# A change to a kernel

A Trainium2 kernel in raw Bass. Each change is traced through the code before it is run; then its result is given, and at the end why.

## The inputs

From the reference program:

~~~python
D_MODEL = 1024
BATCH = 1
SEQ = 1024
DEPTH = 1
MEM_LEN = 256
HEAD_DIM = 64
SWA_HEADS = 8
SWA_KV_HEADS = 2
WINDOW = 128
BLOCK = 128
N_BUCKETS = 32
MAX_DISTANCE = 128
GLA_HEADS = 4
GLA_DK = 32
GLA_DV = 64
GLA_RANK = 16
GLA_TAU = 16.0
GLA_CHUNK = 32
MEM_HEADS = 4
D_FF = 2816
EPS = 1e-6
SWA_Q_W = SWA_HEADS * HEAD_DIM
SWA_KV_W = SWA_KV_HEADS * HEAD_DIM
GLA_QK_W = GLA_HEADS * GLA_DK
GLA_V_W = GLA_HEADS * GLA_DV
MEM_Q_W = MEM_HEADS * HEAD_DIM
MIX_W = SWA_Q_W + GLA_V_W + MEM_Q_W
IN_SIZES = (SWA_Q_W, SWA_KV_W, SWA_KV_W, GLA_QK_W, GLA_QK_W, GLA_V_W, GLA_V_W, GLA_RANK, MEM_Q_W)
IN_W = SWA_Q_W + 2 * SWA_KV_W + 2 * GLA_QK_W + 2 * GLA_V_W + GLA_RANK + MEM_Q_W
kernel_name = "hymba_swa_sink_gla_memxattn_macaron"
_drawn_inputs = setup_inputs
def setup_inputs(seed: int = 0) -> dict:
    key = jax.random.key(seed)
    ks = jax.random.split(key, 24)
    L, D = DEPTH, D_MODEL
    return {
        "x": _normal(ks[0], (BATCH, SEQ, D), 1.0),
        "mem": _normal(ks[1], (BATCH, MEM_LEN, D), 1.0),
        "ffn1_norm": _gain(ks[2], (L, D)),
        "ffn1_w_gate": _normal(ks[3], (L, D, D_FF), D ** -0.5),
        "ffn1_w_up": _normal(ks[4], (L, D, D_FF), D ** -0.5),
        "ffn1_w_down": _normal(ks[5], (L, D_FF, D), D_FF ** -0.5),
        "mix_norm": _gain(ks[6], (L, D)),
        "mem_norm": _gain(ks[7], (L, D)),
        "w_in": _normal(ks[8], (L, D, IN_W), D ** -0.5),
        "w_mem_kv": _normal(ks[9], (L, D, 2 * MEM_Q_W), D ** -0.5),
        "swa_q_norm": _gain(ks[10], (L, HEAD_DIM)),
        "swa_k_norm": _gain(ks[11], (L, HEAD_DIM)),
        "swa_sinks": _normal(ks[12], (L, SWA_HEADS), 0.5),
        "rel_bias": _normal(ks[13], (N_BUCKETS, SWA_HEADS), 0.2),
        "gla_w_gate_up": _normal(ks[14], (L, GLA_RANK, GLA_QK_W), GLA_RANK ** -0.5),
        "gla_b_gate": _normal(ks[15], (L, GLA_QK_W), 0.01),
        "gla_out_norm": _gain(ks[16], (L, GLA_DV)),
        "mem_q_norm": _gain(ks[17], (L, HEAD_DIM)),
        "mem_k_norm": _gain(ks[18], (L, HEAD_DIM)),
        "w_out": _normal(ks[19], (L, MIX_W, D), MIX_W ** -0.5),
        "ffn2_norm": _gain(ks[20], (L, D)),
        "ffn2_w_gate": _normal(ks[21], (L, D, D_FF), D ** -0.5),
        "ffn2_w_up": _normal(ks[22], (L, D, D_FF), D ** -0.5),
        "ffn2_w_down": _normal(ks[23], (L, D_FF, D), D_FF ** -0.5),
    }
def setup_inputs(seed=0):
    import zlib
    import numpy as np
    out = dict(_drawn_inputs(seed))
    spreads = {}
    factors = {'mem_norm': 8.0,
     'swa_q_norm': 8.0,
     'swa_k_norm': 8.0,
     'swa_sinks': 64.0,
     'rel_bias': 13.095,
     'gla_b_gate': 43.909,
     'gla_out_norm': 11.306,
     'mem_q_norm': 8.0,
     'mem_k_norm': 8.0,
     'ffn2_norm': 3.103}
    for name, (base, spread) in spreads.items():
        noise = np.random.default_rng([zlib.crc32(name.encode()), seed]).standard_normal(out[name].shape)
        drawn = base * np.exp(spread * noise) if base else spread * noise
        out[name] = __import__('jax').numpy.asarray(drawn.astype(out[name].dtype))
    for name, factor in factors.items():
        out[name] = (out[name] * factor).astype(out[name].dtype)
    return out
~~~

## The kernel

This version passes the check below. Parts that the changes do not touch are left out, as marked.

~~~python
from contextlib import ExitStack
import itertools
import numpy as np
import concourse.bass as bass
from concourse import mybir
F32 = mybir.dt.float32
F32R = mybir.dt.float32r
U8 = mybir.dt.uint8
ALU = mybir.AluOpType
ACT = mybir.ActivationFunctionType
AX = mybir.AxisListType
P = 128
D = 1024
T = 1024
KT = D // P
HALF = 512
NHALF = T // HALF
# ... lines 18 to 20 left out
KB = 1024
EPS = 1e-6
MEM = 256
NB = T // P
HEAD = 64
# ... lines 26 to 32 left out
LEVELS = 8
SPLITS = LEVELS - 1
# ... lines 35 to 50 left out
def build(nc, x_in, mem_in, w_gate1, w_up1, w_down1, w_proj, w_mem, w_out, w_gate2, w_up2, w_down2, gains_in,
# ... lines 52 to 54 left out
    with ctx:
        sb = lambda name, shape, dt=F32: ctx.enter_context(nc.sbuf_tensor(name, shape, dt))
        sem = lambda name: ctx.enter_context(nc.semaphore(name))
# ... lines 58 to 60 left out
        ident = sb("ident", [P, P])
# ... lines 62 to 64 left out
        eps = sb("eps", [P, 1])
# ... lines 66 to 73 left out
        masks = sb("masks", [P, SPLITS, HEAD], U8)
        rstd_tok = sb("rstd_tok", [P, KT + 2])
        places = itertools.count()
        def place(at, *tensors):
            skip = [(f"skip{next(places)}", [P, at // 4], F32)] if at else []
            return phase(*skip, *tensors)[len(skip):]
        xT, hT_hi, hT_lo = place(0, ("xT", [P, KT, T], F32), ("hT_hi", [P, KT, T], F32R), ("hT_lo", [P, KT, T], F32R))
        qg, kg = zip(*[place((48 + 32 * i) * KB, (f"qg{i}", [P, SPLITS, P], F32), (f"kg{i}", [P, SPLITS, P], F32))
# ... lines 82 to 88 stand in the diff
        act_dram = nc.dram_tensor("act_dram", (len(PARTS) * PAIRS * P, HALF), F32, kind="Internal").ap()
        x_dram = nc.dram_tensor("x_dram", (D, T), F32, kind="Internal").ap()
        his, los, raws = ({}, {}), ({}, {}), ({}, {})
        for f, order in enumerate((PARTS, PARTS[4::-1] + PARTS[5:])):
            for c, r in enumerate(order):
                his[f][r], los[f][r] = place((32 + 16 * c) * KB, (f"hi{r}_{f}", [P, KK, HALF], F32R),
                                             (f"lo{r}_{f}", [P, KK, HALF], F32R))
                raws[f][r] = place((40 + 16 * c) * KB, (f"raw{r}_{f}", [P, KK, HALF], F32))[0]
            los[f]["B22"] = place(24 * KB, (f"loB22_head{f}", [P, KK, HALF], F32R))[0]
            his[f]["B12"], los[f]["B12"] = his[f][("T4", "T2")[f]], his[f]["T3"]
        raws[1]["T1"] = place(112 * KB, ("rawT1_first", [P, KK, HALF], F32))[0]
        ring8 = place(196 * KB, ("ring8", [P, 2, HALF], F32R))[0]
        ring, w_raw = place(144 * KB, ("ring", [P, RING, 2, HALF], F32R), ("w_raw", [P, 2, 4, HALF], F32))
        ring_raw = place(144 * KB, ("ring_raw", [P, RING, 2, HALF], F32))[0]
        down_raw = place(144 * KB, ("down_raw", [P, DOWN_RING, 2, HALF], F32))[0]
        down_ring = place(144 * KB, ("down_ring", [P, DOWN_RING, 2, HALF], F32R))[0]
        wd = [dict(zip(("11", "21", "22", "12"), place(32 * KB, *[(f"wd{q}", [P, PAIRS, HALF], F32)
                                                                  for q in ("11", "21", "22", "12")]))),
              dict(zip(("22", "21", "11"), place(46 * KB, *[(f"wd{q}_mirrored", [P, PAIRS, HALF], F32)
                                                            for q in ("22", "21", "11")])))]
        wd12_mirrored = (place(32 * KB, ("wd12_low", [P, 7, HALF], F32))[0],
                         place(112 * KB, ("wd12_high", [P, PAIRS - 7, HALF], F32))[0])
        G11, U11, act11 = place(188 * KB, ("G11", [P, HALF], F32), ("U11", [P, HALF], F32), ("act11", [P, HALF], F32))
        (G12, U12, G22, U22, G21, act22, act21, act12, actT1, actT2, actT3, actT4) = place(0, *[
            (n, [P, HALF], F32) for n in ("G12", "U12", "G22", "U22", "G21", "act22", "act21", "act12",
                                          "actT1", "actT2", "actT3", "actT4")])
        squares = {0: place(128 * KB, ("squares0", [P, KT, HALF], F32))[0],
                   1: place(80 * KB, ("squares1", [P, KT, HALF], F32))[0]}
        rel_bias, bucket_of = place(188 * KB, ("rel_bias", [N_BUCKETS + 1, SWA_HEADS], F32),
                                    ("bucket_of", [N_BUCKETS + 1, ROW], F32))
        bias_row = place(194 * KB, ("bias_row", [SWA_HEADS, ROW], F32))[0]
        masks_f, spans_raw = place(120 * KB, ("masks_f", [P, LEVELS, P], F32), ("spans_raw", [P, LEVELS, P], F32))
        memT, memT_hi, memT_lo = place(96 * KB, ("memT", [P, KT, MEM], F32), ("memT_hi", [P, KT, MEM], F32R),
                                       ("memT_lo", [P, KT, MEM], F32R))
        qT, mqT = place(96 * KB, ("qT", [P, 4, T], F32), ("mqT", [P, 2, T], F32))
        kT, mkT, mv, vg, gqk, log_a, ggT = place(
            144 * KB, ("kT", [P, T], F32), ("mkT", [P, 2, MEM], F32), ("mv", [P, 2, 2 * P], F32),
            ("vg", [P, NB, 3 * P], F32), ("gqk", [P, 2, T], F32), ("log_a", [P, NB, P], F32), ("ggT", [P, 2, T], F32))
        p_hi, p_lo = place(120 * KB, ("p_hi", [P, 3, D], F32R), ("p_lo", [P, 3, D], F32R))
        w_rank = place(176 * KB, ("w_rank", [P, KT, RANK_ROWS], F32))[0]
        p_raw = place(184 * KB, ("p_raw", [P, 3, D], F32))[0]
        (PT1, spans, Pg1, A_T0, A_T1, decays, edges, k_hat_tok, state, span_end, chunk_decay, row_max, shift, sink_shift,
         sink_exp, row_sum, row_inv) = place(
            120 * KB,
            ("PT1", [P, 2, HALF], F32), ("spans", [P, SPLITS + 1, P], F32), ("Pg1", [P, 4, 2 * P], F32),
            ("A_T0", [P, GLA_HEADS, P], F32), ("A_T1", [P, GLA_HEADS, P], F32),
            ("decays", [P, SPLITS + 2, P], F32), ("edges", [P, 2, 2, P], F32), ("k_hat_tok", [P, P], F32),
            ("state", [P, GLA_DV], F32), ("span_end", [P, NB], F32), ("chunk_decay", [P, NB], F32),
            ("row_max", [P, 8], F32), ("shift", [P, 12], F32), ("sink_shift", [P, 8], F32),
            ("sink_exp", [P, 8], F32), ("row_sum", [P, 12], F32), ("row_inv", [P, 12], F32))
        A_T = (A_T0, A_T1)
        square_hi = place(180 * KB, ("square_hi", [P, 2, HALF], F32R))[0]
        square_lo = place(196 * KB, ("square_lo", [P, 2, HALF], F32R))[0]
        bias, Pg0 = place(184 * KB, ("bias", [P, SWA_HEADS, 2 * P], F32), ("Pg0", [P, 4, 2 * P], F32))
        P_of = [Pg0[:], Pg1[:], rstd[:].rearrange("p (h k) -> p h k", h=4)]
        PT = (glu, PT1, glu)
        ps = ctx.enter_context(nc.psum_tensor("ps", [P, 8, HALF], F32))
# ... lines 146 to 158 left out
        (tok_summed, proj_ready, proj_taken, mem_hi_ready, mem_lo_ready, mem_split, mem_summed, mem_rooted, mem_normed, gate_ready,
         gate_biased, gate_min, gate_log, gate_summed, pool_product, diag_summed, diag_taken, head_squared, head_summed,
         head_rooted, head_normed, out_gate_tanh, out_gate_ready, out_added, gla_gated, gla_hi_ready, gla_lo_ready, state_cleared,
         head_inverted) = [sem(n) for n in (
            "tok_summed proj_ready proj_taken mem_hi_ready mem_lo_ready mem_split mem_summed mem_rooted mem_normed gate_ready "
# ... lines 164 to 166 left out
        scored, probs_ready, inverted, scaled, turned, pt_ready, values_done, shifted, sums_ready = [sem(n) for n in (
            "scored probs_ready inverted scaled turned pt_ready values_done shifted sums_ready").split()]
        (biased, swa_hi_ready, swa_lo_ready, mem_y_hi_ready, mem_y_lo_ready, spans_landed, span_summed, decay_ready, q_gated,
         k_gated, edge_ready, diag_set, level_ready, level_taken, k_hat_turned, k_hat_copied, kv_ready, state_ready,
         state_spread, o_ready, o_copied) = [sem(n) for n in (
            "biased swa_hi_ready swa_lo_ready mem_y_hi_ready mem_y_lo_ready spans_landed span_summed decay_ready q_gated "
# ... lines 173 to 205 left out
        def upper(t, l):
            s = P >> (l + 1)
            return t.rearrange("p (a u c) -> p a u c", u=2, c=s)[:, :, 1, :]
# ... lines 209 to 211 left out
        def wait(eng, s, value):
            if isinstance(value, int) and value <= 0:
                return
            eng.wait_ge(s, value)
# ... lines 216 to 253 left out
        def x_in_place(dve, f, h, m):
            if f == 0:
                dve.wait_ge(x_landed[4 * h + m // 2], 16)
            else:
                dve.wait_ge(out_added, out_count(2 * m + h))
                dve.wait_ge(proj_ready, NG + 1 if h == 0 and m < KK else NG + 2 * KT)
# ... lines 260 to 374 left out
        def head_gated(dve, f, h, a, at, out_):
# ... lines 376 to 381 left out
            nc.vector.tensor_tensor(out_[:], ps[:, pair_bank(h, a, 1), :], at[:], ALU.mult).then_inc(acted, 1)
# ... lines 383 to 510 left out
        def ffn_scalar(act, f):
# ... lines 512 to 545 left out
            def op(i, s, last):
                to = ahead(i, s, last)
# ... lines 548 to 595 left out
        def ffn_vector(dve, f):
# ... lines 597 to 602 left out
            def gated(i, out_, u, g, n_added, n_silu, name, n_t):
# ... lines 604 to 610 left out
                nc.vector.tensor_tensor(out_[:], u, g[:], ALU.mult).then_inc(acted, 1)
# ... lines 612 to 627 left out
            def op(i, s, last):
                to = ahead(i, s, last)
# ... lines 630 to 767 left out
        def down_add(dve, f, p, n, mh, h, bank, j):
# ... lines 769 to 779 left out
            nc.vector.scalar_tensor_tensor(out=dst, in0=ps[:, bank + j, :], scalar=0.5, in1=dst,
                                           op0=ALU.mult, op1=ALU.add).then_inc(down_added, 1)
# ... lines 782 to 816 left out
        def down_vector(dve, f):
# ... lines 818 to 820 left out
            for q in range(DOWN_STEPS):
                if f == 0 and q == 40:
                    dve.wait_ge(masks_landed, 16)
                    for l in range(SPLITS):
                        nc.vector.tensor_copy(masks[:, l, :].rearrange("p (a c) -> p a c", c=P >> (l + 1)),
                                              upper(masks_f[:, l, :], l)).then_inc(masks_ready, 1)
# ... lines 827 to 869 left out
        def down_sync(sp, f):
# ... lines 871 to 891 left out
            for k in range(17, 2 * DOWN_STEPS, 2):
# ... lines 893 to 899 left out
                if f == 0 and k in (91, 97, 103):
                    sp.wait_ge(masks_ready, SPLITS)
                    sp.wait_ge(bias_stored, 16)
                    unit_sync(sp, (k - 91) // 6)
        def spans_pool(pool):
# ... lines 905 to 910 left out
            pool.wait_ge(span_built, SPLITS)
            for l in range(SPLITS):
                c = P >> (l + 1)
                mid = lower(at, l)[:, :, c - 1:c].to_broadcast([P, HEAD // c, c])
                nc.gpsimd.tensor_tensor(upper(spans_raw[:, l, :], l), upper(at, l), mid, ALU.subtract).then_inc(span_built, 1)
                nc.gpsimd.tensor_tensor(lower(spans_raw[:, l, :], l), mid, lower(at, l), ALU.subtract).then_inc(span_built, 1)
            pool.wait_ge(span_built, 3 * SPLITS)
# ... lines 918 to 939 left out
        def norm_root(act, n, halves=range(NHALF)):
            for h in halves:
                bank = ps[:, BANK_NORM + h, :]
                act.wait_ge(norm_summed, NHALF * n + h + 1)
                nc.scalar.activation(bank, bank, ACT.Sqrt, bias=eps[:, 0:1], scale=1.0 / D).then_inc(norm_rooted, 1)
# ... lines 945 to 983 left out
        def norm_vector(dve, n, m, h):
            dve.wait_ge(h_hi_ready, split_count(n, m, h))
            dve.wait_ge(op_ready, Base(0).down_op + 2 * 6 * PAIRS)
            nc.vector.scalar_tensor_tensor(out=part(hT_lo, m, h), in0=part(xT, m, h), scalar=gains[:, n, m:m + 1],
                                           in1=part(hT_hi, m, h).bitcast(F32), op0=ALU.mult,
                                           op1=ALU.subtract).then_inc(h_ready, 1)
        def norm_pool(pool, n):
            started = set()
            for m, h in square_steps(n):
# ... lines 993 to 999 left out
                if h not in started:
                    started.add(h)
                    nc.gpsimd.tensor_scalar(acc, glu[:, c % 2, :], 1.0, 1.0, ALU.mult, ALU.mult).then_inc(sumsq_added, 1)
# ... lines 1003 to 1019 left out
        def unit_scalar(act, u):
            s = u % 3
            act.wait_ge(p_landed[s], 16 * (u // 3 + 1))
            if u < 3:
                act.wait_ge(masks_ready, SPLITS)
                act.wait_ge(spans_stored, 16)
            if u == NPROJ:
                act.wait_ge(span_summed, NB)
            if u == NPROJ + 1:
                act.wait_ge(turned, unit_count(1, NB - 1))
            if u == NPROJ + 2:
                act.wait_ge(values_done, unit_count(1, NB - 1))
            wait(act, proj_ready, unit_free(u))
# ... lines 1033 to 1038 stand in the diff
            nc.vector.tensor_tensor(w_rank[:], p_raw[:, s, :].rearrange("p (k c) -> p k c", c=P)[:, :, 0:RANK_ROWS],
                                    gains[:, 1, :].unsqueeze(2).to_broadcast([P, KT, RANK_ROWS]), ALU.mult
                                    ).then_inc(p_ready, 1)
        def unit_vector(dve, u, engine=None):
            s = u % 3
            dve.wait_ge(p_hi_ready, u + 1 - (u > RANK_UNIT))
# ... lines 1045 to 1052 left out
        for n in PROJ[3:]:
            if n == "mv0":
                groups += [("mv", 0), ("mv", 1)]
# ... lines 1056 to 1061 left out
        gi = {g: i for i, g in enumerate(groups)}
        NG = len(groups)
        def units_of(name):
            return {"v": [0, 1, 2], "mv": [6, 7]}.get(name) or [PROJ.index(name)]
# ... lines 1066 to 1073 left out
        for m in range(KT):
            last_group[NPROJ + m] = NG + max(out_count(2 * m), out_count(2 * m + 1))
        normed = [("mk0", 0), ("mk1", 0)] + [(n, h) for n in ("k", "q0", "q1", "q2", "q3", "mq0", "mq1")
                                             for h in range(NHALF)]
        def normed_at(i):
            n, h = normed[i]
            cols = slice(h * HALF, (h + 1) * HALF)
            if n[:2] == "mk":
                return mkT[:, int(n[2]), :], head_gains[:, 3:4]
            if n[:2] == "mq":
                return mqT[:, int(n[2]), cols], head_gains[:, 2:3]
# ... lines 1085 to 1087 left out
        def width(i):
            return MEM if normed[i][0][:2] == "mk" else HALF
# ... lines 1090 to 1117 left out
        def head_root(act, i, w):
            act.wait_ge(head_summed, i + 1)
            nc.scalar.activation(head_bank(i, w), head_bank(i, w), ACT.Sqrt, bias=eps[:, 0:1],
                                 scale=1.0 / HEAD).then_inc(head_rooted, 1)
        def head_norm(dve, i, at, gain, w):
# ... lines 1123 to 1126 left out
            nc.vector.scalar_tensor_tensor(out=at, in0=at, scalar=gain, in1=bank, op0=ALU.mult, op1=ALU.mult
                                           ).then_inc(head_normed, 1)
        DELAY = 2
        def proj_bank(i):
            return i % 4 if i < NG - 2 else 6 + i - (NG - 2)
# ... lines 1132 to 1147 left out
        def proj_tensor(pe):
            for i, (n, h) in enumerate(groups):
# ... lines 1150 to 1154 left out
                wait(pe, proj_taken, i - 3)
                if i == NG - 2:
                    pe.wait_ge(diag_taken, 1)
                if i == NG - 1:
                    spans_of(pe, 0)
                    pe.wait_ge(proj_taken, NG - 2)
# ... lines 1161 to 1163 left out
                if n in ("mv", "mk0", "mk1"):
# ... lines 1165 to 1167 left out
                for k in range(0 if n == "glr" else KT):
                    kc = slice(k * P, (k + 1) * P)
                    if n == "v":
                        pe.wait_ge(h_ready, split_count(1, k, h // 4))
                        tok = slice(h * P, (h + 1) * P)
                        mm = split_product(nc, ps[:, i % 4, 0:3 * P], hT_hi[:, k, tok], hT_lo[:, k, tok],
                                           p_hi[:, 0:3, kc], p_lo[:, 0:3, kc], k == 0, k == KT - 1)
                    elif n == "mv":
                        tok = slice(h * P, (h + 1) * P)
                        mm = split_product(nc, ps[:, i % 4, 0:2 * P], memT_hi[:, k, tok], memT_lo[:, k, tok],
                                           p_hi[:, 0:2, kc], p_lo[:, 0:2, kc], k == 0, k == KT - 1)
                    elif n in ("mk0", "mk1"):
                        s = us[0] % 3
                        mm = split_product(nc, ps[:, i % 4, 0:MEM], p_hi[:, s, kc], p_lo[:, s, kc],
                                           memT_hi[:, k, :], memT_lo[:, k, :], k == 0, k == KT - 1)
                    else:
                        s = us[0] % 3
# ... lines 1185 to 1190 stand in the diff
                    pe.wait_ge(down_added, Base(1).evict)
                    for t in range(NB):
                        mm = nc.tensor.matmul(ps[:, 5, t:t + 1], rstd[:, t * P:(t + 1) * P], ones[:, 0:1],
                                              start=True, stop=True)
                    mm.then_inc(tok_summed, 1)
                    norm_sum(pe, 1)
                if i == NB - 1:
# ... lines 1198 to 1202 left out
                    nc.tensor.matmul(ps[:, 4, 0:MEM], ones[:, :], memT[:, 0, :], start=True, stop=True
                                     ).then_inc(mem_summed, 1)
                small = delayed(i)
                if small and small[0] == "gate":
                    g = small[1]
                    pe.wait_ge(proj_taken, gi[("glr", g)] + 1)
# ... lines 1209 to 1218 left out
                if i == gi[("k", 1)]:
                    pe.wait_ge(gains_scaled, 4)
                    pe.wait_ge(pool_product, 1)
                    for t in range(NB):
                        mm = nc.tensor.matmul(ps[:, 6, t * GLA_HEADS:(t + 1) * GLA_HEADS], ggT[:, 0, blk(t)], head_of[:, :],
# ... lines 1224 to 1236 left out
        def mem_split_vector(dve):
            for k in range(KT):
                dve.wait_ge(mem_hi_ready, k + 1)
                nc.vector.scalar_tensor_tensor(out=memT_lo[:, k, :], in0=memT[:, k, :], scalar=mem_gain[:, k:k + 1],
                                               in1=memT_hi[:, k, :].bitcast(F32), op0=ALU.mult,
                                               op1=ALU.subtract).then_inc(mem_lo_ready, 1)
        def proj_scalar(act):
            mem_split_scalar(act)
            act.wait_ge(tok_summed, 1)
            nc.scalar.activation(ps[:, 5, 0:KT], ps[:, 5, 0:KT], ACT.Sqrt, bias=eps[:, 0:1],
# ... lines 1247 to 1251 left out
            for i, (n, h) in enumerate(groups):
                for u in prefetch.get(i, []):
                    unit_scalar(act, u)
                if i == NB - 1:
                    act.wait_ge(mem_summed, 1)
                    nc.scalar.activation(ps[:, 5, KT:KT + 2], ps[:, 5, KT:KT + 2], ACT.Sqrt, bias=eps[:, 0:1],
                                         scale=1.0 / D).then_inc(mem_rooted, 1)
                    nc.scalar.activation(ps[:, 4, 0:MEM], ps[:, 4, 0:MEM], ACT.Sqrt, bias=eps[:, 0:1],
                                         scale=1.0 / D).then_inc(mem_rooted, 1)
                small = delayed(i)
                if small and small[0] == "gate":
# ... lines 1263 to 1267 left out
                    nc.scalar.activation(bank, bank, ACT.Exp, scale=-1.0).then_inc(gate_log, 1)
# ... lines 1269 to 1272 left out
                if (n, h) in normed:
                    j = normed.index((n, h))
                    act.wait_ge(proj_taken, i + 1)
# ... lines 1276 to 1278 left out
        def proj_vector(dve):
            mem_split_vector(dve)
            dve.wait_ge(mem_rooted, 1)
            nc.vector.reciprocal(rstd_tok[:, 0:KT], ps[:, 5, 0:KT]).then_inc(mem_normed, 1)
            dve.wait_ge(mem_normed, 1)
            for i, (n, h) in enumerate(groups):
                if i == 3:
                    norm_recip(dve, 1)
                if i == NB:
                    dve.wait_ge(mem_rooted, 3)
                    nc.vector.reciprocal(rstd_tok[:, KT:KT + 2], ps[:, 5, KT:KT + 2]).then_inc(mem_normed, 1)
                    nc.vector.reciprocal(memT[:, 0, :], ps[:, 4, 0:MEM]).then_inc(mem_normed, 1)
                    dve.wait_ge(mem_normed, 3)
                for u in prefetch.get(i, []):
                    unit_vector(dve, u)
                if i == RANK_AT:
                    rank_weights(dve)
                if i == NG - 1:
# ... lines 1297 to 1304 stand in the diff
                if n == "v":
                    ins = nc.vector.tensor_scalar(vg[:, h, :], bank[:, 0:3 * P], rstd_tok[:, h:h + 1], None, ALU.mult)
                elif n == "mv":
                    ins = nc.vector.tensor_scalar(mv[:, h, :], bank[:, 0:2 * P], rstd_tok[:, KT + h:KT + h + 1], None,
                                                  ALU.mult)
                elif n in ("mk0", "mk1"):
                    ins = nc.vector.tensor_tensor(mkT[:, int(n[2]), :], bank[:, 0:MEM], memT[:, 0, :], ALU.mult)
                elif n == "gq":
                    ins = nc.vector.scalar_tensor_tensor(out=gqk[:, 0, cols], in0=bank, scalar=float(GLA_DK) ** -0.5,
                                                         in1=rstd[:, cols], op0=ALU.mult, op1=ALU.mult)
                elif n == "glr":
                    ins = nc.vector.tensor_tensor(glu[:, h, :], bank, rstd[:, cols], ALU.mult)
                else:
                    at = {"gk": lambda: gqk[:, 1, cols], "k": lambda: kT[:, cols],
                          "g": lambda: ggT[:, int(n[2]), cols], "m": lambda: mqT[:, int(n[2]), cols],
                          "q": lambda: qT[:, int(n[1]), cols]}
                    dst = at[n if n in at else n[0]]()
                    ins = nc.vector.tensor_tensor(dst, bank, rstd[:, cols], ALU.mult)
                ins.then_inc(proj_taken, 1)
                small = delayed(i)
                if small and small[0] == "gate":
# ... lines 1326 to 1329 left out
                    nc.vector.tensor_tensor(of, of, gate_bias[:].unsqueeze(1).to_broadcast([P, 4, P]), ALU.add
# ... lines 1331 to 1339 left out
                if i == gi[("q0", 0)]:
# ... lines 1341 to 1346 left out
        def blk(n):
            return slice(n * P, (n + 1) * P)
        def band(n):
            return slice(P, 2 * P) if n == 0 else slice(0, 2 * P)
        def key_tiles(n, u):
            return (1,) if n == 0 and u < 2 else (0, 1)
        SCORE_BANK = (0, 2, 0)
        TURN_BANK = (2, 4, 4)
        VALUE_BANK, O_BANK, LEVEL_BANK, SPAN_BANK = 6, 7, 4, 2
        def swa_head(c):
            return 4 * (c // 2 % 2) + 2 * (c // 4) + c % 2
        def unit_count(u, n):
            return 3 * n + u + 1
        def probs_count(u, n):
# ... lines 1361 to 1368 stand in the diff
            if u == 0:
                wait(pe, probs_ready, probs_count(2, n - 1))
            elif n:
                pe.wait_ge(decay_ready, 4 * n + 4)
            keys = slice(n * P - P + band(n).start, n * P + P)
            for jj in range(2):
                for g in range(2):
                    r = slice(g * HEAD, (g + 1) * HEAD)
                    at = slice(jj * 2 * P + band(n).start, (jj + 1) * 2 * P)
                    mm = nc.tensor.matmul(ps[:, score_bank(u, n) + g, at], qT[r, 2 * u + jj, blk(n)], kT[r, keys],
                                          start=True, stop=True)
            mm.then_inc(scored, 1)
        def spans_of(pe, n):
            wait(pe, pt_ready, unit_count(0, n - 1))
# ... lines 1383 to 1389 left out
        def bias_max(dve, u, n):
            dve.wait_ge(scored, unit_count(u, n))
            wait(dve, turned, unit_count(u, n - 1))
            for i in range(4):
                c = 4 * u + i
                s = ps[:, score_bank(u, n) + i // 2, (i % 2) * 2 * P + band(n).start:(i % 2 + 1) * 2 * P]
                nc.vector.tensor_tensor_reduce(out=P_of[u][:, i, band(n)], in0=s, in1=bias[:, swa_head(c), band(n)], scale=1.0,
                                               scalar=sinks[:, swa_head(c):swa_head(c) + 1], op0=ALU.add, op1=ALU.max,
                                               accum_out=row_max[:, c:c + 1]).then_inc(biased, 1)
            dve.wait_ge(biased, 8 * n + 4 * u + 4)
            hs = slice(4 * u, 4 * u + 4)
            nc.vector.tensor_scalar(shift[:, hs], row_max[:, hs], -1.0, None, ALU.mult).then_inc(shifted, 1)
            own = sinks[:].rearrange("p (g u j) -> p g u j", g=2, u=2)[:, :, u, :]
            two = lambda t: t[:, hs].rearrange("p (g j) -> p g j", g=2)
            nc.vector.tensor_tensor(two(sink_shift), own, two(row_max), ALU.subtract
                                    ).then_inc(shifted, 1)
        def gate_edges(dve, n):
            dve.wait_ge(decay_ready, 4 * n + 4)
            wait(dve, o_ready, n - 1)
            wait(dve, k_hat_turned, n - 1)
            nc.vector.tensor_tensor(edges[:, n % 2, :, :], decays[:, SPLITS:SPLITS + 2, :], gqk[:, :, blk(n)], ALU.mult
                                    ).then_inc(edge_ready, 1)
        def denominators(dve, u, n):
            hs = slice(4 * u, 4 * u + 4)
            dve.wait_ge(probs_ready, probs_count(u, n))
            nc.vector.tensor_tensor(row_sum[:, hs], row_sum[:, hs], sink_exp[:, hs], ALU.add).then_inc(sums_ready, 1)
# ... lines 1416 to 1430 stand in the diff
                wait(pe, pt_ready, unit_count(2, n - 1))
                wait(pe, swa_lo_ready, n)
                wait(pe, mem_y_lo_ready, n)
                wait(pe, o_copied, n)
                for l in range(SPLITS):
                    c = P >> (l + 1)
# ... lines 1437 to 1443 stand in the diff
                if u == 0:
                    pe.wait_ge(biased, 8 * n + 8)
                elif u == 1:
                    pe.wait_ge(level_taken, SPLITS * (n + 1))
                else:
                    pe.wait_ge(pt_ready, unit_count(1, n))
# ... lines 1450 to 1456 stand in the diff
                pe.wait_ge(level_taken, SPLITS * (n + 1))
                nc.tensor.transpose(ps[:, VALUE_BANK, 0:P], edges[:, n % 2, 1, :], ident[:, :]).then_inc(k_hat_turned, 1)
            def key_values(n):
                pe.wait_ge(k_hat_copied, n + 1)
                for h in range(GLA_HEADS):
                    r = slice(h * GLA_DK, (h + 1) * GLA_DK)
# ... lines 1463 to 1465 left out
            def gla_out(n):
                pe.wait_ge(level_taken, SPLITS * (n + 1))
# ... lines 1468 to 1476 left out
            def values(u, n):
                pe.wait_ge(pt_ready, unit_count(u, n))
# ... lines 1479 to 1481 left out
                for kt in tiles:
                    for g in range(2):
                        r = slice(g * HEAD, (g + 1) * HEAD)
                        mm = nc.tensor.matmul(ps[r, VALUE_BANK, u * 2 * P:(u + 1) * 2 * P], vg[:, n - 1 + kt, r],
                                              PT[u][:, kt, g * 2 * P:(g + 1) * 2 * P], start=kt == tiles[0], stop=kt == 1)
                mm.then_inc(values_done, 1)
            def mem_values(n):
                pe.wait_ge(pt_ready, unit_count(2, n))
                pe.wait_ge(o_copied, n + 1)
                for t in range(2):
                    for kt in range(2):
                        for a in range(2):
                            r = slice(a * HEAD, (a + 1) * HEAD)
                            at = 2 * P + t * P
                            mm = nc.tensor.matmul(ps[r, O_BANK, at:at + P], mv[:, kt, (2 * t + a) * HEAD:(2 * t + a + 1) * HEAD],
                                                  PT[2][:, kt, (2 * a + t) * P:(2 * a + t + 1) * P],
                                                  start=kt == 0, stop=kt == 1)
# ... lines 1499 to 1510 stand in the diff
                else:
                    pe.wait_ge(probs_ready, probs_count(2, n))
                    head_sum(pe, GLA_OUT, HALF)
                    head_sum(pe, GLA_OUT + 1, HALF)
                turn(1, n)
# ... lines 1516 to 1518 left out
                if more:
                    scores(pe, 1, n + 1)
                    key_values(n)
                    turn(2, n)
                    values(0, n)
                else:
                    values(0, n)
                    turn(2, n)
# ... lines 1527 to 1529 left out
        def mix_scalar(act):
            def gate_decays(n):
                act.wait_ge(span_summed, n + 1)
                wait(act, q_gated, n)
# ... lines 1534 to 1536 left out
                nc.scalar.activation(total, ps[:, SPAN_BANK + 1, HALF - 1:HALF], ACT.Copy, scale=1.0 / GLA_TAU
                                     ).then_inc(decay_ready, 1)
                nc.scalar.activation(decays[:, 0:SPLITS + 1, :],
                                     ps[:, SPAN_BANK:SPAN_BANK + 2, :].rearrange("p b (l t) -> p (b l) t", t=P), ACT.Exp,
                                     scale=1.0 / GLA_TAU).then_inc(decay_ready, 1)
                act.wait_ge(decay_ready, 4 * n + 1)
                nc.scalar.activation(chunk_decay[:, n:n + 1], total, ACT.Exp).then_inc(decay_ready, 1)
                nc.scalar.activation(decays[:, SPLITS + 1, :], ps[:, SPAN_BANK + 1, 3 * P:4 * P], ACT.Exp, bias=total,
                                     scale=-1.0 / GLA_TAU).then_inc(decay_ready, 1)
            def exps(u, n):
                act.wait_ge(shifted, 5 * n + 2 * u + 1)
                for i in range(4):
                    p, c = P_of[u][:, i, band(n)], 4 * u + i
                    nc.scalar.activation(p, p, ACT.Exp, bias=shift[:, c:c + 1], accum_out=row_sum[:, c:c + 1]
                                         ).then_inc(probs_ready, 1)
                act.wait_ge(shifted, 5 * n + 2 * u + 2)
                nc.scalar.activation(sink_exp[:, 4 * u:4 * u + 4], sink_shift[:, 4 * u:4 * u + 4], ACT.Exp
                                     ).then_inc(probs_ready, 1)
            def mem_exps(n):
                act.wait_ge(shifted, 5 * n + 5)
# ... lines 1557 to 1563 stand in the diff
                act.wait_ge(turned, unit_count(u, n))
                if u == 0:
                    wait(act, values_done, unit_count(2, n - 1))
                elif u == 1:
                    wait(act, values_done, unit_count(1, n - 1))
                else:
                    act.wait_ge(values_done, unit_count(0, n))
                tiles = key_tiles(n, u)
                at = slice(tiles[0], 2)
# ... lines 1573 to 1578 left out
            def o_copy(n):
                act.wait_ge(o_ready, n + 1)
                nc.scalar.activation(gqk[:, :, blk(n)], ps[:, O_BANK, 0:2 * P].rearrange("p (j t) -> p j t", j=2), ACT.Copy
                                     ).then_inc(o_copied, 1)
            def out_gate(n):
                wait(act, out_gate_ready, n)
                nc.scalar.activation(tanh_of[:], ggT[:, :, blk(n)], ACT.Tanh, scale=0.5).then_inc(out_gate_tanh, 1)
            def first_square(c):
                act.wait_ge(o_copied, NB // 2)
                act.wait_ge(scored, unit_count(1, NB // 2 - 1))
                head_square(act, GLA_OUT + c, gla_item(c)[2], HALF)
            def swa_hi(n):
                act.wait_ge(values_done, unit_count(1, n))
                nc.scalar.activation(hT_hi[:, 0:4, blk(n)], ps[:, VALUE_BANK, :].rearrange("p (j t) -> p j t", j=4), ACT.Copy
                                     ).then_inc(swa_hi_ready, 1)
            def mem_hi(n):
# ... lines 1595 to 1600 stand in the diff
                more = n + 1 < NB
                exps(1, n)
                mem_exps(n)
                pt_copy(0, n)
                if more:
                    gate_decays(n + 1)
# ... lines 1607 to 1615 left out
                    exps(0, n + 1)
                    out_gate(n)
                pt_copy(2, n)
                swa_hi(n)
                if n in FIRST_SQUARE_AT:
# ... lines 1621 to 1641 stand in the diff
                for l in range(SPLITS):
                    c = P >> (l + 1)
                    a = HEAD // c
                    to = A_T[n % 2][:].rearrange("p h (a u c) -> p h a u c", u=2, c=c)[:, :, :, 1, :]
                    mask = masks[:, l, :].rearrange("p (a c) -> p a c", c=c).unsqueeze(1).to_broadcast([P, GLA_HEADS, a, c])
                    got = ps[:, LEVEL_BANK:LEVEL_BANK + GLA_HEADS, l * HEAD:(l + 1) * HEAD].rearrange(
                        "p h (a c) -> p h a c", c=c)
                    if l:
                        dve.wait_ge(level_taken, SPLITS * n + l)
                    nc.vector.copy_predicated(to, mask, got).then_inc(level_taken, 1)
            def update_state(n):
# ... lines 1653 to 1656 left out
                dve.wait_ge(decay_ready, 4 * n + 3)
                nc.vector.scalar_tensor_tensor(out=state[:], in0=state[:], scalar=chunk_decay[:, n:n + 1],
                                               in1=ps[:, VALUE_BANK, P:P + GLA_DV], op0=ALU.mult, op1=ALU.add
                                               ).then_inc(state_ready, 1)
            def gate_out(n):
                dve.wait_ge(out_gate_tanh, n + 1)
                nc.vector.scalar_tensor_tensor(out=ggT[:, :, blk(n)], in0=tanh_of[:], scalar=1.0, in1=ggT[:, :, blk(n)],
                                               op0=ALU.add, op1=ALU.mult).then_inc(out_gate_ready, 1)
            def swa_lo(n):
                dve.wait_ge(swa_hi_ready, n + 1)
                nc.vector.tensor_tensor(hT_lo[:, 0:4, blk(n)], ps[:, VALUE_BANK, :].rearrange("p (j t) -> p j t", j=4),
                                        hT_hi[:, 0:4, blk(n)].bitcast(F32), ALU.subtract).then_inc(swa_lo_ready, 1)
            def mem_lo(n):
                dve.wait_ge(mem_y_hi_ready, n + 1)
# ... lines 1671 to 1678 stand in the diff
                    gate_edges(dve, n)
                if not more:
                    gate_out(n - 1)
                denominators(dve, 1, n)
                take_levels(n)
                if more:
                    bias_max(dve, 0, n + 1)
                mem_denominators(n)
                if more:
# ... lines 1688 to 1694 stand in the diff
                    gate_out(n)
                    gla_norm(dve, 0)
                swa_lo(n)
# ... lines 1698 to 1704 stand in the diff
                nc.gpsimd.tensor_tensor(A_T[n % 2][:], ident[:].unsqueeze(1).to_broadcast([P, GLA_HEADS, P]),
                                        diag_of[:, n, :].unsqueeze(2).to_broadcast([P, GLA_HEADS, P]), ALU.mult
                                        ).then_inc(diag_set, 1)
# ... lines 1708 to 1721 stand in the diff
                pool.wait_ge(state_ready, n + 1)
                pool.wait_ge(o_ready, n + 1)
                nc.gpsimd.tensor_tensor(state_heads[:], state[:].unsqueeze(1).to_broadcast([P, GLA_HEADS, GLA_DV]),
                                        head_of[:].unsqueeze(2).to_broadcast([P, GLA_HEADS, GLA_DV]), ALU.mult
                                        ).then_inc(state_spread, 1)
# ... lines 1727 to 1729 left out
            pool.wait_ge(proj_ready, NG)
# ... lines 1731 to 1743 left out
        def gla_item(c):
            j, h = c % 2, c // 2
            cols = slice(h * HALF, (h + 1) * HALF)
            return j, cols, gqk[:, j, cols]
# ... lines 1748 to 1751 left out
        def gla_norm(dve, c):
# ... lines 1753 to 1756 left out
            nc.vector.tensor_tensor(at, at, ggT[:, j, cols], ALU.mult).then_inc(gla_gated, 1)
# ... lines 1758 to 1764 left out
        def out_tensor(pe):
            def product(g, tiles):
                m, h = g // 2, g % 2
                s = (NPROJ + m) % 3
                cols = slice(h * HALF, (h + 1) * HALF)
                pe.wait_ge(p_ready, NPROJ + m + 1)
                for k in tiles:
# ... lines 1772 to 1777 left out
                    kc = slice(k * P, (k + 1) * P)
# ... lines 1779 to 1783 left out
            for g in range(4):
# ... lines 1785 to 1787 left out
                if g == 0:
                    pe.wait_ge(pt_ready, unit_count(2, NB - 1))
# ... lines 1790 to 1830 left out
        def out_vector(dve):
# ... lines 1832 to 1841 left out
            for i, g in enumerate(OUT_ORDER):
# ... lines 1843 to 1856 left out
                dve.wait_ge(proj_ready, NG + i + 1)
# ... lines 1858 to 1879 left out
        def _(sp):
# ... lines 1881 to 1901 left out
            sp.wait_ge(biased, 8 * NB)
            unit_sync(sp, NPROJ)
            sp.wait_ge(turned, unit_count(0, NB - 1))
# ... lines 1905 to 1924 left out
        def _(pool):
            nc.gpsimd.memset(eps[:], EPS).then_inc(const_set, 1)
# ... lines 1927 to 1930 left out
            pool.dma_start(bias_dram.rearrange("(h p u) -> h p u", h=SWA_HEADS, p=P),
                           bias_row[:].unsqueeze(1).to_broadcast([SWA_HEADS, P, ROW])).then_inc(bias_stored, 16)
# ... lines 1933 to 1936 left out
            pool.wait_ge(proj_taken, gi[("gq", 1)] + 1)
            nc.gpsimd.tensor_tensor(ggT[:, 0, :], gqk[:, 0, :], gqk[:, 1, :], ALU.mult).then_inc(pool_product, 1)
# ... lines 1939 to 1986 left out
        def _(dve):
# ... lines 1988 to 2017 left out
            for c, by in ((0, float(HEAD) ** -0.5), (2, float(HEAD) ** -0.5), (4, 0.5)):
                nc.vector.tensor_scalar(head_gains[:, c:c + 1], head_gains[:, c:c + 1], by, None,
                                        ALU.mult).then_inc(gains_scaled, 1)
# ... lines 2021 to 2078 left out
    at = {"q": 0, "k": 512, "v": 640, "gq": 768, "gk": 896, "gv": 1024, "gg": 1280, "glr": 1536, "mq": 1552}
# ... lines 2080 to 2122 left out
~~~

## The check

Each version is built for the chip and then run in the instruction-level simulator with its race detector on. The run must end, and the outputs must be finite and agree with the reference within bounds. A version can fail by a data race, a semaphore race, a deadlock, NaN or inf, wrong values, a read of memory that it has not written, or a refusal by the build. The simulator fills memory that was never written with NaN and refuses most reads of bytes that still belong to an earlier tile. The race detector takes semaphore waits and drains, with what follows from them, as order. Queue order serves between TensorE's matmuls and transposes, except in the row-tile case below; on another engine it does not order a compute instruction's write after an earlier compute instruction's read, whatever the distance. It also counts as data races, when nothing orders them, two engines on one PSUM bank and 32-partition quadrant, reads included; two matmuls from different row tiles of one tiling mode into one bank and quadrant; and two Pool instructions in which different Q7 cores both read or both write the same 16 partitions, the cores being counted from each operand's start partition. A wait on an engine's compute instruction covers its earlier compute instructions. Most reads of SBUF or PSUM bytes last written under another tensor's name are refused, padding included.

## Change 1, to the kernel above

~~~diff
--- before.py
+++ after.py
@@ -82,7 +82,9 @@
                        for i in range(2)])
         state_heads = place(55 * KB, ("state_heads", [P, GLA_HEADS, GLA_DV], F32))[0]
         tanh_of = place(87 * KB, ("tanh_of", [P, 2, P], F32))[0]
-        kg_first = place(196 * KB, ("kg_first", [P, SPLITS, P], F32))[0]
+        hi_raw, lo_raw = place(32 * KB, ("hi_raw", [P, KT, T], F32), ("lo_raw", [P, KT, T], F32))
+        qg_first, kg_first = hi_raw[:, 0:SPLITS, 2 * P:3 * P], hi_raw[:, 0:SPLITS, 3 * P:4 * P]
+        probs_first = lo_raw[:, 0:4, 2 * P:4 * P]
         glu, rstd = place(196 * KB, ("glu", [P, NHALF, HALF], F32), ("rstd", [P, T], F32))
         spans_dram = nc.dram_tensor("spans_dram", (P, LEVELS, P), F32, kind="Internal").ap()
         bias_dram = nc.dram_tensor("bias_dram", (SWA_HEADS * P * ROW,), F32, kind="Internal").ap()
@@ -1033,6 +1035,7 @@
             nc.scalar.activation(p_hi[:, s, :], p_raw[:, s, :], ACT.Copy).then_inc(p_hi_ready, 1)
         RANK_UNIT = PROJ.index("glr")
         RANK_AT = 4
+        MEM_SCORES_AT = 2
         def rank_weights(dve):
             s = RANK_UNIT % 3
             dve.wait_ge(p_landed[s], 16 * (RANK_UNIT // 3 + 1))
@@ -1185,6 +1188,8 @@
                         cols = slice(h * HALF, (h + 1) * HALF)
                         mm = split_product(nc, ps[:, proj_bank(i), :], p_hi[:, s, kc], p_lo[:, s, kc],
                                            hT_hi[:, k, cols], hT_lo[:, k, cols], k == 0, k == KT - 1)
+                    if i == NG - 1 and k == MEM_SCORES_AT:
+                        mem_scores(pe, 0)
                 mm.then_inc(proj_ready, 1)
                 if i == 1:
                     pe.wait_ge(sumsq_added, sumsq_count(1))
@@ -1297,8 +1302,10 @@
                     dve.wait_ge(bias_landed, 16)
                     bias_max(dve, 0, 0)
                     bias_max(dve, 1, 0)
+                    denominators(dve, 0, 0)
                     gate_edges(dve, 0)
-                    denominators(dve, 0, 0)
+                    mem_max(dve, 0)
+                    gate_q(dve, 0)
                 dve.wait_ge(proj_ready, i + 1)
                 bank = ps[:, proj_bank(i), :]
                 cols = slice(h * HALF, (h + 1) * HALF)
@@ -1361,8 +1368,12 @@
             return 14 * n + min(5 * u + 5, 14)
         def scaled_count(u, n):
             return 12 * n + 4 * u + 4
+        def qg_of(n):
+            return qg[n % 2][:] if n else qg_first
+        def probs_of(u, n):
+            return probs_first if (u, n) == (2, 0) else P_of[u]
         def kg_of(n):
-            return kg[n % 2] if n else kg_first
+            return kg[n % 2][:] if n else kg_first
         def score_bank(u, n):
             return LEVEL_BANK if (u, n) == (1, 0) else SCORE_BANK[u]
         def scores(pe, u, n):
@@ -1416,15 +1427,26 @@
             dve.wait_ge(sums_ready, 2 * n + u + 1)
             wait(dve, scaled, scaled_count(u, n - 1))
             nc.vector.reciprocal(row_inv[:, hs], row_sum[:, hs]).then_inc(inverted, 1)
+        def mem_scores(pe, n):
+            wait(pe, biased, 8 * n + 4)
+            for t in range(2):
+                for a in range(2):
+                    r = slice(a * HEAD, (a + 1) * HEAD)
+                    mm = nc.tensor.matmul(ps[:, SCORE_BANK[2] + a, t * MEM:(t + 1) * MEM], mqT[r, t, blk(n)],
+                                          mkT[r, t, :], start=True, stop=True)
+            mm.then_inc(scored, 1)
+        def mem_max(dve, n):
+            dve.wait_ge(scored, unit_count(2, n))
+            wait(dve, probs_ready, probs_count(2, n - 1))
+            nc.vector.tensor_reduce(shift[:, 8:12], ps[:, SCORE_BANK[2]:SCORE_BANK[2] + 2, :].rearrange(
+                "p a (b k) -> p (a b) k", k=MEM), AX.X, ALU.max, negate=True).then_inc(shifted, 1)
+        def gate_q(dve, n):
+            dve.wait_ge(decay_ready, 4 * n + 2)
+            wait(dve, level_ready, n - 1)
+            nc.vector.tensor_tensor(qg_of(n), decays[:, 0:SPLITS, :],
+                                    gqk[:, 0, blk(n)].unsqueeze(1).to_broadcast([P, SPLITS, P]), ALU.mult
+                                    ).then_inc(q_gated, 1)
         def mix_tensor(pe):
-            def mem_scores(n):
-                wait(pe, biased, 8 * n + 4)
-                for t in range(2):
-                    for a in range(2):
-                        r = slice(a * HEAD, (a + 1) * HEAD)
-                        mm = nc.tensor.matmul(ps[:, SCORE_BANK[2] + a, t * MEM:(t + 1) * MEM], mqT[r, t, blk(n)],
-                                              mkT[r, t, :], start=True, stop=True)
-                mm.then_inc(scored, 1)
             def levels(n):
                 pe.wait_ge(q_gated, n + 1)
                 pe.wait_ge(k_gated, n + 1)
@@ -1437,7 +1459,7 @@
                     for h in range(GLA_HEADS):
                         r = slice(h * GLA_DK, (h + 1) * GLA_DK)
                         to = ps[:, LEVEL_BANK + h, l * HEAD:(l + 1) * HEAD].rearrange("p (a c) -> p a c", c=c)
-                        mm = nc.tensor.matmul(to, kg_of(n)[r, l, :], upper(qg[n % 2][r, l, :], l), start=True, stop=True)
+                        mm = nc.tensor.matmul(to, kg_of(n)[r, l, :], upper(qg_of(n)[r, l, :], l), start=True, stop=True)
                 mm.then_inc(level_ready, 1)
             def turn(u, n):
                 pe.wait_ge(scaled, scaled_count(u, n))
@@ -1450,7 +1472,7 @@
                 for kt in key_tiles(n, u):
                     for i in range(4):
                         tr = nc.tensor.transpose(ps[:, TURN_BANK[u] + kt, i * P:(i + 1) * P],
-                                                 P_of[u][:, i, kt * P:(kt + 1) * P], ident[:, :])
+                                                 probs_of(u, n)[:, i, kt * P:(kt + 1) * P], ident[:, :])
                 tr.then_inc(turned, 1)
             def turn_k_hat(n):
                 pe.wait_ge(edge_ready, n + 1)
@@ -1499,12 +1521,14 @@
                 mm.then_inc(values_done, 1)
             for n in range(NB):
                 more = n + 1 < NB
-                mem_scores(n)
                 if n == 0:
+                    turn(0, n)
                     pe.wait_ge(proj_taken, NG)
-                    pe.wait_ge(biased, 8)
-                levels(n)
-                turn(0, n)
+                    levels(n)
+                else:
+                    mem_scores(pe, n)
+                    levels(n)
+                    turn(0, n)
                 if more:
                     scores(pe, 0, n + 1)
                     spans_of(pe, n + 1)
@@ -1557,7 +1581,7 @@
                 wait(act, turned, unit_count(2, n - 1))
                 for i in range(4):
                     c = 8 + i
-                    nc.scalar.activation(P_of[2][:, i, :], ps[:, SCORE_BANK[2] + i // 2, (i % 2) * MEM:(i % 2 + 1) * MEM],
+                    nc.scalar.activation(probs_of(2, n)[:, i, :], ps[:, SCORE_BANK[2] + i // 2, (i % 2) * MEM:(i % 2 + 1) * MEM],
                                          ACT.Exp, bias=shift[:, c:c + 1], accum_out=row_sum[:, c:c + 1]
                                          ).then_inc(probs_ready, 1)
             def pt_copy(u, n):
@@ -1595,6 +1619,8 @@
                 act.wait_ge(values_done, unit_count(2, n))
                 nc.scalar.activation(hT_hi[:, 6:8, blk(n)], ps[:, O_BANK, 2 * P:4 * P].rearrange("p (j t) -> p j t", j=2),
                                      ACT.Copy).then_inc(mem_y_hi_ready, 1)
+            act.wait_ge(proj_taken, gi[("mv", 1)] + 1)
+            nc.scalar.activation(rstd_tok[:, 0:1], eps[:], ACT.Exp)
             gate_decays(0)
             exps(0, 0)
             for n in range(NB):
@@ -1621,21 +1647,10 @@
                     first_square(FIRST_SQUARE_AT.index(n))
                 mem_hi(n)
         def mix_vector(dve):
-            def mem_max(n):
-                dve.wait_ge(scored, unit_count(2, n))
-                wait(dve, probs_ready, probs_count(2, n - 1))
-                nc.vector.tensor_reduce(shift[:, 8:12], ps[:, SCORE_BANK[2]:SCORE_BANK[2] + 2, :].rearrange(
-                    "p a (b k) -> p (a b) k", k=MEM), AX.X, ALU.max, negate=True).then_inc(shifted, 1)
             def mem_denominators(n):
                 dve.wait_ge(probs_ready, probs_count(2, n))
                 wait(dve, scaled, scaled_count(2, n - 1))
                 nc.vector.reciprocal(row_inv[:, 8:12], row_sum[:, 8:12]).then_inc(inverted, 1)
-            def gate_q(n):
-                dve.wait_ge(decay_ready, 4 * n + 2)
-                wait(dve, level_ready, n - 1)
-                nc.vector.tensor_tensor(qg[n % 2][:], decays[:, 0:SPLITS, :],
-                                        gqk[:, 0, blk(n)].unsqueeze(1).to_broadcast([P, SPLITS, P]), ALU.mult
-                                        ).then_inc(q_gated, 1)
             def take_levels(n):
                 dve.wait_ge(level_ready, n + 1)
                 dve.wait_ge(diag_set, n + 1)
@@ -1671,8 +1686,6 @@
                 nc.vector.tensor_tensor(hT_lo[:, 6:8, blk(n)],
                                         ps[:, O_BANK, 2 * P:4 * P].rearrange("p (j t) -> p j t", j=2),
                                         hT_hi[:, 6:8, blk(n)].bitcast(F32), ALU.subtract).then_inc(mem_y_lo_ready, 1)
-            gate_q(0)
-            mem_max(0)
             for n in range(NB):
                 more = n + 1 < NB
                 if n:
@@ -1688,7 +1701,7 @@
                     if n:
                         gate_out(n - 1)
                     update_state(n)
-                    gate_q(n + 1)
+                    gate_q(dve, n + 1)
                     bias_max(dve, 1, n + 1)
                 else:
                     unit_vector(dve, NPROJ)
@@ -1698,7 +1711,7 @@
                 mem_lo(n)
                 if more:
                     denominators(dve, 0, n + 1)
-                    mem_max(n + 1)
+                    mem_max(dve, n + 1)
         def mix_pool(pool):
             def set_diagonal(n):
                 wait(pool, o_ready, n - 1)
@@ -1708,14 +1721,14 @@
             def gate_k(n):
                 pool.wait_ge(decay_ready, 4 * n + 2)
                 wait(pool, level_ready, n - 1)
-                nc.gpsimd.tensor_tensor(kg_of(n)[:], decays[:, 0:SPLITS, :],
+                nc.gpsimd.tensor_tensor(kg_of(n), decays[:, 0:SPLITS, :],
                                         gqk[:, 1, blk(n)].unsqueeze(1).to_broadcast([P, SPLITS, P]), ALU.mult
                                         ).then_inc(k_gated, 1)
             def scale(u, n):
                 pool.wait_ge(inverted, unit_count(u, n))
                 at = band(n) if u < 2 else slice(0, MEM)
                 for i in range(4):
-                    p = P_of[u][:, i, at]
+                    p = probs_of(u, n)[:, i, at]
                     nc.gpsimd.tensor_scalar(p, p, row_inv[:, 4 * u + i:4 * u + i + 1], 1.0, ALU.mult, ALU.mult
                                             ).then_inc(scaled, 1)
             def spread_state(n):
~~~

### Trace

1. The diff, in order.
 - Placement: `kg_first` leaves 196 KB. `hi_raw` (32–64 KB) and `lo_raw` (64–96 KB) lie over `hT_hi` and `hT_lo`. `qg_first`, `kg_first` and `probs_first` are slices of them.
 - `MEM_SCORES_AT = 2`; the PE issues `mem_scores(pe, 0)` inside group NG-1 (banks 0, 1; `biased`, `scored`).
 - DVE at `i == NG - 1`: `denominators` moves ahead of `gate_edges`; `mem_max(0)` and `gate_q(0)` are added.
 - Helpers `qg_of`, `probs_of`, `kg_of` return APs. `mem_scores`, `mem_max` and `gate_q` move outward.
 - `levels`, `turn`, `mem_exps` and `scale` use the new operands.
 - PE at n=0: `turn(0)`, wait on `proj_taken`, `levels(0)`; the explicit `biased` 8 wait goes.
 - ACT: a wait on `proj_taken` and an Exp into `rstd_tok[:, 0:1]`.

2. Byte map. One k row of `hi_raw` is 4 KB. `qg_first` takes bytes 1024–1535 of rows k=0..6, and `kg_first` takes 1536–2047. `probs_first` takes 1024–2047 of rows k=0..3 from 64 KB. `qg0` is at 48–51.5 KB and `kg0` at 51.5–55 KB, crossing rows k=4, 5. `state_heads` is 55–56 KB, while row 5's slices are 53–54 KB, so they are apart. `qg1` starts at 80 KB, above `probs_first`, which ends at 78 KB. No SBUF growth: both raw tensors overlay existing space.

3. Does the early `gate_q(0)` overwrite `hT_hi` that the PE still needs? It writes tokens 256–383 during NG-1. DVE has passed `dve.wait_ge(proj_ready, i + 1)` for i=NG-2, and `mem_max` has waited for `scored` 3, so groups through NG-2 are complete. Group NG-1 reads `hT_hi[:, k, cols]`. The comprehension over `range(NHALF)` in `normed` and the use of `gi[("gq", 1)]` as the finished pair indicate h=0 then h=1, so `cols` is 512–1023. The line that builds `groups` is left out; the last entry is taken as h=1. Then the bytes are disjoint.

4. `kg_first` is written by Pool in `gate_k(0)` after `decay_ready` 2, which follows `span_summed` 1 from `spans_of(pe, 0)`, so the `hT` reads of groups through NG-2 are over, and its tokens 384–511 are apart from the columns of group NG-1 (step 3). `probs_first` is written by ACT after `shifted` 5. The count at n=0 is 2 + 2 from `bias_max` and 1 from `mem_max`, hence 5, which also follows `scored` 3. `lo_raw` tokens 256–511 are then read only by earlier groups.

5. Name rule. `levels(0)` reads `hi_raw` bytes written by `gate_q(0)` and `gate_k(0)` under that tensor. `turn(2,0)` reads all of `probs_first`: four activations fill 256 columns each and Pool scales in place. Later, `swa_hi` rewrites rows 0:4, `mem_hi` rows 6:8, and the GLA pass rows 4:6 (those lines are left out), all as `hT_hi`, before the output product. `swa_lo(2)` and `swa_lo(3)` rewrite the `probs_first` bytes.

6. Are those rewrites ordered after the n=0 reads? `swa_hi(2)` waits `values_done` of (1,2), a PE instruction after `levels(0)` and `turn(2,0)`. `gate_q(2)` and `gate_k(2)` overwrite row 4 and 5 pieces and wait `level_ready` 1, which is `levels(0)`. Closed.

7. `mem_scores(pe, 0)` in the k loop. `wait(pe, biased, 4)` orders it after DVE's reads of banks 0 and 1 by `bias_max(0,0)`. Group NG-1 accumulates in `proj_bank` = 6+1 = 7, so bits of that bank are untouched; the Trainium skill's PSUM page keeps a start's clear inside its own bank. Row tile a writes bank 0+a, so two row tiles never share a bank. `mm` is reassigned by later k, so `proj_ready` attaches to k=7.

8. Are `mqT` and `mkT` normalised at k=2? A printed guard, old and new, is `biased` 4, which covers DVE's earlier `head_norm` calls. `ggT[:, 0, :]` serves as scratch for `pool_product`, which the PE reads right after group ("k", 1), so the gg groups come after k, and `normed` ends with mq1. If gg0 and gg1 are the last four groups, ("mq1", 1) is NG-5 and with `DELAY = 2` its norm happens by NG-3, before DVE's NG-1 block. The order of `PROJ` is left out, so this rests on an inference. Nothing printed contradicts it.

9. Cycle check. PE at k=2 needs `biased` 4; DVE needs `scored` 1, whose issue lies in left-out lines before the k loop, and `bias_landed`. DVE's `denominators(0,0)` needs `probs_ready` 5 from ACT, which needs `span_summed` 1 (`spans_of(pe, 0)` is before the loop) and `shifted`. `gate_edges` needs `decay_ready` 4, produced by ACT before `exps(0,0)`. `mem_max` needs `scored` 3, released after k=2. `gate_q` needs `decay_ready` 2. Only then DVE waits `proj_ready` NG, which does not wait on it. `scored` 2 must also precede k=2; `bias_max(1,0)` already sits ahead of the final take. No cycle.

10. PE at n=0: `turn(0,0)` waits `scaled` 4 and `biased` 8. The PE has issued group NG-1, and with it `proj_ready` NG, by then, and on DVE `inverted` 1 comes ahead of the wait for `proj_ready` NG. Pool's exact order is left out, but `gate_k(0)` has `level_ready` -1 and `set_diagonal(0)` has `o_ready` -1, so neither depends on `levels(0)`. Bank: `key_tiles(0,0)` is (1,), so bank 3, a span bank. ACT read it in `gate_decays(0)` before `exps(0,0)`, and the chain `probs_ready`, `inverted`, `scaled` reaches the PE. Closed.

11. The removed `biased` 8 before `levels(0)`: `levels` writes banks 4–7, with 4 and 5 read by `bias_max(1,0)`. `turn(0,0)` holds `pe.wait_ge(biased, 8 * n + 8)` ahead of it. Banks 6 and 7 are covered by `proj_taken` NG.

12. ACT's `pt_copy(0,0)` writes `glu` half 1 earlier than before. The old `kg_first` there is gone. The gate matmuls read `glu` earlier on the PE than `turned` 1. `mem_exps(0)` no longer writes `rstd`, which DVE still needs for NG-1's take; at n=1 it writes `rstd` after `shifted` 10, later than that take.

13. `decays` reuse: `gate_decays(1)` waits `q_gated` 1, and `gate_edges(0)` is still ahead of `gate_q(0)` on DVE, so it is covered.

14. The bare ACT Exp writes `rstd_tok[:, 0:1]`. Its last visible reader is the v group h=0 take; v groups precede `for n in PROJ[3:]`, so `proj_taken` for ("mv", 1) covers it. `eps` is finite and written. No printed later reader exists.

15. Operand forms. `upper(qg_of(n)[r, l, :], l)` splits a contiguous 128-element run. All slices are float32 and SBUF. DVE and Pool inputs start at partition 0, and Pool's cores keep their own partitions.

16. Forecast: no fault found. The riskiest access is `gate_q(0)` writing over `hT_hi` while NG-1 runs, closed by the proj_ready NG-1 wait and the half-1 columns. Next is `mem_scores` at k=2, closed by `biased` 4. The remaining doubt is the left-out group order.

Verdict before the run: it passes the check (chance of passing: 82 in 100).

### Result

The version passed the check. It also gave the right result on a Trainium2 chip.

## Why change 1 passed

A near version failed with a data race:

~~~text
RaceCondition: Single-core race (core 0)
READ(kg_first) without proper synchronization with prior op WRITE(glu) which is Activation instruction #599, but this READ is only synchronized with Activation instructions through #589.
Prior Instruction I-3123 : ACT Activation wait:S[turned]>=1 out=[dt.float32@glu_set+512:[[1024, 128], [1, 512]]] in=[dt.float32@ps_set+1536:[[4096, 128], [1, 512]], 0, 1, 0] func=ActivationFunctionType.Copy  update:S[pt_ready]++1
[cut]
~~~

From that version to this one:

~~~diff
--- before.py
+++ after.py
@@ -84,6 +84,6 @@
         tanh_of = place(87 * KB, ("tanh_of", [P, 2, P], F32))[0]
         hi_raw, lo_raw = place(32 * KB, ("hi_raw", [P, KT, T], F32), ("lo_raw", [P, KT, T], F32))
-        qg_first, probs_first = hi_raw[:, 0:SPLITS, 2 * P:3 * P], lo_raw[:, 0:4, 2 * P:4 * P]
-        kg_first = place(196 * KB, ("kg_first", [P, SPLITS, P], F32))[0]
+        qg_first, kg_first = hi_raw[:, 0:SPLITS, 2 * P:3 * P], hi_raw[:, 0:SPLITS, 3 * P:4 * P]
+        probs_first = lo_raw[:, 0:4, 2 * P:4 * P]
         glu, rstd = place(196 * KB, ("glu", [P, NHALF, HALF], F32), ("rstd", [P, T], F32))
         spans_dram = nc.dram_tensor("spans_dram", (P, LEVELS, P), F32, kind="Internal").ap()
@@ -1374,5 +1374,5 @@
             return probs_first if (u, n) == (2, 0) else P_of[u]
         def kg_of(n):
-            return kg[n % 2] if n else kg_first
+            return kg[n % 2][:] if n else kg_first
         def score_bank(u, n):
             return LEVEL_BANK if (u, n) == (1, 0) else SCORE_BANK[u]
@@ -1722,5 +1722,5 @@
                 pool.wait_ge(decay_ready, 4 * n + 2)
                 wait(pool, level_ready, n - 1)
-                nc.gpsimd.tensor_tensor(kg_of(n)[:], decays[:, 0:SPLITS, :],
+                nc.gpsimd.tensor_tensor(kg_of(n), decays[:, 0:SPLITS, :],
                                         gqk[:, 1, blk(n)].unsqueeze(1).to_broadcast([P, SPLITS, P]), ALU.mult
                                         ).then_inc(k_gated, 1)
~~~

The place that could most easily have broken is the 196 KB region. `glu` fills 196–200 KB, and ACT's `pt_copy(0, 0)` writes its second half, floats 512–1023. In the kernel before the change `kg_first` also began at 196 KB, with 7 × 128 = 896 floats, so floats 512–895 were shared. There the PE issued `levels(n)` before `turn(0, n)`, so ACT's wait on `turned` covered the reads of `kg_first`.

The change puts `turn(0, n)` first at n = 0, so `turned` 1 no longer says that `levels(0)` has read its operand. The near version kept `kg_first = place(196 * KB, ...)`. Its message names READ(`kg_first`) against WRITE(`glu`) by I-3123, which waits `S[turned]>=1` and writes `glu_set+512`. The reader is cut; the only read of `kg_first` in the printed code is the matmul of `levels(0)`, through `kg_of(0)`.

The passing version takes `kg_first` from `hi_raw[:, 0:SPLITS, 3 * P:4 * P]`. Those bytes are dead once Pool has passed the wait for `decay_ready` 2 in `gate_k(0)`, which follows `span_summed` 1 and so the groups through NG-2, while group NG-1 reads columns 512–1023; and `gate_k(2)`, which overwrites part of them, waits for `level_ready` 1.

The deciding rule comes from the check: a write and another engine's read of the same bytes need an order through semaphore waits or drains and what follows from them, and a write into `glu` after `turned` 1 had none against a later read.

The trace in hindsight. The forecast was right. Step 12 met the decisive place: "`pt_copy(0,0)` writes `glu` half 1 earlier than before. The old `kg_first` there is gone." It did not link this to `levels(0)` now following `turn(0,0)`, and step 16 ranked `gate_q(0)` over `hT_hi` as riskier. Steps 3 and 8 rested on the left-out order of `groups` and `PROJ`; the pass is consistent with both: no race was reported between `gate_q(0)` and the reads of `hT_hi`, or on `mqT`, and the values were right. Steps 5 and 10 leaned on left-out GLA rewrites and Pool order; the pass shows no unordered access there. The chip run gave the right result as well.

To carry over. When a change moves one PE instruction group ahead of another, list the waits on the moved group's semaphore that also protected the other group's operands, and check every tensor placed over those bytes, here `glu` over the old `kg_first`.
